# A change to a kernel

A Trainium2 kernel in Tile. Each change is traced through the code before it is run; then its result is given, and at the end why.

## The inputs

From the reference program:

~~~python
D_MODEL = 1024
BATCH = 1
SEQ = 256
DEPTH = 2
D_RNN = 1024
RNN_BLOCKS = 16
RNN_BLOCK = D_RNN // RNN_BLOCKS
CONV_A = 4
LRU_C = 8.0
HEAD_DIM = 64
ATTN_GROUPS = ((128, 1), (512, 4), (2048, 16))
N_GROUPS = len(ATTN_GROUPS)
HEADS_PER_GROUP = 4
N_ATTN_HEADS = N_GROUPS * HEADS_PER_GROUP
D_ATTN = N_ATTN_HEADS * HEAD_DIM
D_ATTN_OUT = HEADS_PER_GROUP * HEAD_DIM
ROT_DIM = HEAD_DIM // 4
ROPE_THETA = 500000.0
Q_BLOCK = 128
RWKV_HEAD = 64
D_RWKV = 1024
N_RWKV_HEADS = D_RWKV // RWKV_HEAD
DECAY_LORA = 64
AAA_LORA = 64
GATE_LORA = 128
MV_LORA = 32
RWKV_GN_EPS = 64e-5
N_SHIFT = 3 * D_RWKV + DECAY_LORA + AAA_LORA + GATE_LORA
N_BRANCH = 3
IN_SPLITS = (D_RNN, D_RNN, D_ATTN, D_ATTN, D_ATTN, N_SHIFT, N_BRANCH * D_MODEL)
N_IN = sum(IN_SPLITS)
RWKV_SPLITS = (D_RWKV, D_RWKV, D_RWKV, DECAY_LORA, AAA_LORA, GATE_LORA)
D_FF = 2816
CONV_F = 3
ALPHA = (2 * DEPTH) ** 0.25
BETA = (8 * DEPTH) ** -0.25
LN_EPS = 1e-5
~~~

The reference program's inputs, by name, type and shape:

~~~text
x: float32 [1, 256, 1024]
c: float32 [1, 1024]
positions: int32 [1, 256]
mod_w: float32 [2, 1024, 6144]
mod_b: float32 [2, 6144]
w_in: float32 [2, 1024, 10752]
w_in_vres: float32 [1, 1024, 32]
conv_a_w: float32 [2, 4, 1024]
conv_a_b: float32 [2, 1024]
lru_wa: float32 [2, 16, 64, 64]
lru_ba: float32 [2, 1024]
lru_wx: float32 [2, 16, 64, 64]
lru_bx: float32 [2, 1024]
lru_lambda: float32 [2, 1024]
rwkv_mu: float32 [2, 3328]
mu_vres: float32 [1, 32]
w0: float32 [2, 1024]
w2: float32 [2, 64, 1024]
a0: float32 [2, 1024]
a2: float32 [2, 64, 1024]
g2: float32 [2, 128, 1024]
v0: float32 [1, 1024]
v2: float32 [1, 32, 1024]
k_k: float32 [2, 1024]
k_a: float32 [2, 1024]
r_k: float32 [2, 16, 64]
ln_x_w: float32 [2, 1024]
ln_x_b: float32 [2, 1024]
proj_a: float32 [2, 1024, 1024]
proj_b: float32 [2, 256, 1024]
proj_c: float32 [2, 1024, 1024]
w_o: float32 [2, 1024, 1024]
ln1_w: float32 [2, 1024]
ln1_b: float32 [2, 1024]
ffn_up: float32 [2, 1024, 5632]
ffn_conv_w: float32 [2, 3, 5632]
ffn_conv_b: float32 [2, 5632]
ffn_down: float32 [2, 2816, 1024]
ln2_w: float32 [2, 1024]
ln2_b: float32 [2, 1024]
~~~

## The kernel

This version passes the check below. Parts that the changes do not touch are left out, as marked.

~~~python
import math
from contextlib import ExitStack
import numpy as np
import concourse.bass as bass
import concourse.tile as tile
from concourse import mybir
from concourse._compat import with_exitstack
import concourse._compat as _compat
def _quiet(msg, *args, **kwargs):
    pass
_compat.warn_once_per_call_stack = _quiet
_compat.log.warn_once_per_call_stack = _quiet
try:
    bass.log.warn_once_per_call_stack = _quiet
except Exception:
    pass
F32 = mybir.dt.float32
F32R = mybir.dt.float32r
I32 = mybir.dt.int32
AF = mybir.ActivationFunctionType
OP = mybir.AluOpType
AX = mybir.AxisListType
PSUM = bass.MemoryType.PSUM
DRAM = bass.MemoryType.DRAM
S = 256
D = 1024
L = 2
NFF = 22
ALPHA = (2 * L) ** 0.25
KAPPA = math.exp(-0.5)
NEG = -1e30
_PCOLS = [("conv_w", 32), ("conv_b", 8), ("ba", 8), ("bx", 8), ("lam", 8), ("mu", 26), ("w0", 8), ("a0", 8),
          ("k_k", 8), ("k_a", 8), ("r_k", 8), ("lnx_w", 8), ("lnx_b", 8), ("ln1_w", 8), ("ln1_b", 8),
          ("fw", 132), ("fb", 44), ("ln2_w", 8), ("ln2_b", 8), ("mod_b", 48), ("v0", 8), ("mu_v", 1)]
_POFF = {}
# ... lines 36 to 39 left out
NPC = _n
DEBUG = None
WB = 3
TRACE = None
NW = 4
NS2 = 54
NT1 = 16
_TABLES = {AF.Exp: ("exp", "lnexp"), AF.Ln: ("lnexp",), AF.Tanh: ("exp", "gelu", "silu"), AF.Sqrt: ("sqrt",),
           AF.Silu: ("silu",), AF.Gelu_apprx_tanh: ("gelu",), AF.Sin: ("silu",)}
class Flow:
    LAT = 0.2
    SLACK = 3.0
    class Stream:
        def __init__(self, name, gen, prio):
            self.name, self.gen, self.prio = name, gen, prio
            self.dep = self.end = 0.0
            self.wait = None
    def __init__(self):
        self.t = {"PE": 0.0, "ACT": 0.0, "DVE": 0.0, "POOL": 0.0}
        self.done, self.side, self.dense = {}, [], None
        self.cur = self.Stream("", None, 0)
        self.tables = None
    def charge(self, eng, us):
        c = self.cur
        self.t[eng] = max(self.t[eng], c.dep) + us
        c.end = max(c.end, self.t[eng])
    def table(self, func):
        need = _TABLES.get(func)
        if need is not None and self.tables not in need:
            self.tables = need[0]
            self.t["ACT"] += 1.3
    def sync(self, us=0.0):
        self.cur.dep = max(self.cur.dep, self.cur.end + self.LAT + us)
    def mark(self, *key):
        self.done[key] = self.cur.end
    def spawn(self, name, gen, prio):
        s = self.Stream(name, gen, prio)
        s.dep = s.end = self.cur.end
        self.side.append(s)
        self.side.sort(key=lambda z: z.prio)
    def ready(self, s):
        if s.wait is not None:
            if s.wait not in self.done:
                return None
            s.dep = max(s.dep, self.done[s.wait] + self.LAT)
            s.wait = None
        return s.dep
    def step(self, s):
# ... lines 88 to 94 left out
        except StopIteration:
            self.mark(*s.name)
            if s is self.dense:
                self.dense = None
            else:
                self.side.remove(s)
        self.cur = old
    def run(self, gen):
        self.dense = self.Stream(("dense",), gen, 9)
        while self.dense is not None or self.side:
# ... lines 105 to 107 left out
            for s in self.side:
# ... lines 109 to 113 left out
                deps.append((max(d, now), s))
            else:
                s = self.dense
                d = self.ready(s) if s is not None else None
                if d is None or d > now:
                    if d is not None:
# ... lines 120 to 123 left out
class Eng:
    def __init__(self, eng, key, flow):
        self.eng, self.key, self.flow = eng, key, flow
    def __getattr__(self, name):
        f = getattr(self.eng, name)
        def call(*a, **k):
            r = f(*a, **k)
            if TRACE is not None:
                TRACE.append((r.ins.name, self.key))
            o = a[0] if a else k["out"]
            n = 1
            for d in o.shape[1:]:
# ... lines 136 to 143 left out
            elif self.key == "DVE":
                us = 0.08 + 1.04e-3 * n
            else:
                us = 0.1 + 2e-3 * n
            self.flow.charge(self.key, us)
# ... lines 149 to 153 left out
def hybrid_kernel(ctx: ExitStack, tc: tile.TileContext, x, c, positions, mod_w, w_in, w_qkv, w_vres, lru, lora, g2w,
                  v2w, params, w_pa, w_pb, w_pc, w_o, w_up, w_dn, out):
    nc = tc.nc
    fl = Flow()
    V, SC, G, T = Eng(nc.vector, "DVE", fl), Eng(nc.scalar, "ACT", fl), Eng(nc.gpsimd, "POOL", fl), Eng(nc.tensor, "PE", fl)
    const = ctx.enter_context(tc.tile_pool(name="const", bufs=1))
    sb = ctx.enter_context(tc.tile_pool(name="sb", bufs=1))
    wp = ctx.enter_context(tc.tile_pool(name="wp", bufs=3))
    pm = ctx.enter_context(tc.tile_pool(name="pm", bufs=3, space=PSUM))
    px = ctx.enter_context(tc.tile_pool(name="px", bufs=3, space=PSUM))
    dram = ctx.enter_context(tc.tile_pool(name="dram", bufs=2, space=DRAM))
    ctx.enter_context(tc.manual_schedule())
    def mmt():
        return pm.tile([128, 512], F32, name="mm")
    def aux():
        return px.tile([128, 512], F32, name="aux")
    def faux():
        return px.tile([128, 512], F32, name="faux", bufs=2)
    def s2(shape, name, dtype=F32):
        return sb.tile(shape, dtype, name=name, tag="s2", bufs=NS2)
    def t1(shape, name, dtype=F32):
        return sb.tile(shape, dtype, name=name, tag="t1", bufs=NT1)
    def preload():
        nc.scalar.preload_act_table_set("natural_log_exp_and_others")
        fl.table(AF.Ln)
    def flat(t):
        return t.rearrange("p a t -> p (a t)")
    def rows(p):
        return slice(64 * p, 64 * p + 64)
    def c4(t):
        return t.rearrange("p (c t) -> p c t", c=4)
    def par(l, name, i, n=1, rows=128):
        o = _POFF[name] + i
        return P[l][:rows, o:o + n]
    def xs(X, t):
        return X[t // 2][:, t % 2]
    def load_x(src):
        X = [s2([128, 2, S], f"X{i}") for i in range(4)]
        for i in range(4):
            nc.sync.dma_start(X[i], src[:, 2 * i:2 * i + 2])
        return X
    pending, flying = [], []
    wlist, wstate = [], {"dma": 0, "prep": 0, "take": 0, "used": 0}
    wtiles, wready = {}, {}
    def w_dma():
        i = wstate["dma"]
        src, n = wlist[i]
        w = wp.tile([128, 1024], F32, name="w32", bufs=NW)
        nc.sync.dma_start(w[:, :n], src)
        wtiles[i] = w
        wstate["dma"] += 1
    def w_prep():
# ... lines 206 to 211 left out
        hi = wp.tile([128, 1024], F32R, name="whi", bufs=WB)
        lo = wp.tile([128, 1024], F32R, name="wlo", bufs=WB)
# ... lines 214 to 219 left out
    def w_load():
        while wstate["dma"] < min(wstate["prep"] + NW - (len(flying) or bool(pending)), len(wlist)):
            w_dma()
    def more():
        w_load()
        while wstate["prep"] < min(wstate["used"] + WB, len(wlist)):
            if wstate["prep"] == wstate["dma"]:
                w_load()
            w_prep()
    def take():
        more()
        i = wstate["take"]
        wstate["take"] += 1
        fl.cur.dep = wready.pop(i)
        return wtiles.pop(i)
    def used():
        wstate["used"] += 1
    s_bc = const.tile([128, D], F32, name="s_bc")
    nc.sync.dma_start(s_bc, bass.AP(tensor=c.tensor, offset=c.offset, ap=[[0, 128], [1, D]]))
    P = []
    for l in range(L):
        p = const.tile([128, NPC], F32, name=f"par{l}")
        nc.gpsimd.dma_start(p, params[l])
        P.append(p)
    pos = const.tile([128, 2], I32, name="pos")
    nc.gpsimd.dma_start(pos, positions)
    modv = [const.tile([128, 48], F32, name=f"modv{l}") for l in range(L)]
    zero = const.tile([128, 1], F32, name="zero")
# ... lines 248 to 250 left out
    for l in range(L):
        b = const.tile([128, 48], F32, name=f"modb{l}")
# ... lines 253 to 257 left out
    def mod_dma(l, n):
        w = wp.tile([128, 1024], F32, name="w32", bufs=NW)
        nc.sync.dma_start(w, mod_w[l, n])
        return w
    def mod_dot(l, n, w):
        V.tensor_tensor_reduce(w, w, s_bc, 0.5 if n // 8 == 2 else 1.0, modb[l][:, n:n + 1], OP.mult, OP.add,
                               modv[l][:, n:n + 1])
    def tick():
        if flying:
            mod_dot(*flying.pop(0))
        if pending and wstate["dma"] - wstate["prep"] + len(flying) < NW:
            k = pending.pop(0)
            flying.append((*k, mod_dma(*k)))
    def new_h():
        return (sb.tile([128, 8, S], F32R, name="hh"), sb.tile([128, 8, S], F32R, name="hl"))
    def split(hi, lo, src):
        SC.activation(hi, src, AF.Copy)
        fl.sync()
        V.tensor_tensor(lo, src, hi.bitcast(F32), OP.subtract)
    def split_h(hh, hl, t, src, sc, bi):
        h = t1([128, S], "h32")
        G.tensor_scalar(h, src, sc, bi, OP.mult, OP.add)
        SC.activation(hh[:, t], src, AF.Identity, scale=sc, bias=bi)
        fl.sync()
        V.tensor_tensor(hl[:, t], h, hh[:, t].bitcast(F32), OP.subtract)
    H = {}
    def start():
        X = None
        order = [n for t in range(8) for n in (t, 8 + t)]
        ws = [mod_dma(0, n) for n in order[:2]]
        X = load_x(x)
        ws += [mod_dma(0, n) for n in order[2:4]]
        H[0, 0] = new_h()
        for i, n in enumerate(order):
            mod_dot(0, n, ws.pop(0))
            if i + 4 < 16:
                ws.append(mod_dma(0, order[i + 4]))
            else:
                w_dma()
            if n >= 8:
                t = n - 8
                split_h(*H[0, 0], t, xs(X, t), modv[0][:, n:n + 1], modv[0][:, t:t + 1])
    K = {}
    def consts_a():
        ident = const.tile([128, 128], F32, name="ident")
# ... lines 303 to 305 left out
        maskA = const.tile([128, 128], F32, name="maskA")
# ... lines 307 to 313 left out
        ones_d = const.tile([128, 128], F32, name="ones_d")
        V.memset(ones_d, 1.0 / D)
        blk1 = const.tile([128, 128], F32, name="blk1")
        blkm = const.tile([128, 128], F32, name="blkm")
        blkc = const.tile([128, 128], F32, name="blkc")
# ... lines 319 to 323 left out
        epsc = const.tile([128, 3], F32, name="epsc")
# ... lines 325 to 327 left out
        mb0 = const.tile([128, 1], F32, name="mb0")
# ... lines 329 to 331 left out
        pi = const.tile([128, 1], I32, name="pi")
        G.iota(pi, pattern=[[0, 1]], base=0, channel_multiplier=1)
        V.tensor_scalar(pi, pi, 3, None, OP.bitwise_and)
        pf = const.tile([128, 1], F32, name="pf")
# ... lines 336 to 338 left out
        eye4 = const.tile([128, 8, 32], F32, name="eye4")
# ... lines 340 to 342 left out
        for l in range(L):
            o = const.tile([128, 27], F32, name=f"omu{l}")
# ... lines 345 to 347 left out
            for nm in ("w0", "a0", "v0", "ba", "bx", "k_a"):
                o = const.tile([128, 8], F32, name=f"h_{nm}{l}")
                V.tensor_scalar(o, par(l, nm, 0, 8), 0.5, None, OP.mult)
                K[nm, l] = o
            o = const.tile([128, 8], F32, name=f"omka{l}")
            V.tensor_scalar(o, K["k_a", l], -1.0, 1.0, OP.mult, OP.add)
            K["omka", l] = o
    def consts_b():
        am = [const.tile([128, 3, 128], F32, name=f"am{i}") for i in range(2)]
# ... lines 357 to 374 left out
        posf = const.tile([128, 2], F32, name="posf")
        V.tensor_copy(posf, pos)
        invf = const.tile([128, 8], F32, name="invf")
# ... lines 378 to 381 left out
        ang = const.tile([128, 2, 8], F32, name="ang")
# ... lines 383 to 385 left out
        TWO_PI = 2 * math.pi
# ... lines 387 to 389 left out
        for name, shift in (("cos", 0.25), ("sin", 0.0)):
            n = const.tile([128, 2, 8], F32, name="n" + name)
            r = const.tile([128, 2, 8], F32, name="t" + name)
# ... lines 393 to 400 left out
            PI = 3.1415925
# ... lines 402 to 407 left out
        for l in range(L):
            lam = par(l, "lam", 0, 8)
            t = const.tile([128, 6, 8], F32, name=f"sp{l}")
# ... lines 411 to 432 left out
            yield
    jobs = []
    def job(srcs, body, pre=None, mod=None):
        wlist.extend(srcs)
        jobs.append((body, pre, mod))
    def dense():
        for body, pre, mod in jobs:
            if pre is not None:
                pre()
            yield from body()
            if mod is not None:
                if mod != "":
                    pending.append(mod)
                tick()
    def mm3(ps, W, act, koff, k0, nk, n0, width, first, last, need=None):
        hi, lo = W
        for k in range(nk):
            if need is not None and (*need, k) not in fl.done:
                yield (*need, k)
            ah, al = act(k0 + k)
            o = (koff + k) * width + n0
            wh, wl = hi[:, o:o + 128], lo[:, o:o + 128]
            T.matmul(ps, wh, ah, start=first and k == 0, stop=False)
            T.matmul(ps, wh, al, start=False, stop=False)
            T.matmul(ps, wl, ah, start=False, stop=last and k == nk - 1)
            yield
    def after_pe():
        fl.cur.dep = fl.cur.end = fl.t["PE"]
    def feat(src, act, post, pre=None, need=None, mod=None, hneed=None):
        def body():
            for z in need or ():
                if z not in fl.done:
                    yield z
            W = take()
            ps = mmt()[:, :S]
            yield from mm3(ps, W, act, 0, 0, 8, 0, 128, True, True, hneed)
            used()
            after_pe()
            post(ps)
        job([(src, 1024)], body, pre, mod)
    def pairs(ls):
        return lambda k: (ls()[k // 2][0][:, k % 2], ls()[k // 2][1][:, k % 2])
    v_first = dram.tile([4, 128, 2, S], F32, name="v_first", bufs=1)
    Xs = {}
    def layer(l):
        E = {}
        def act1(k):
            hh, hl = H[l, 0]
            return hh[:, k], hl[:, k]
        def act2(k):
            hh, hl = H[l, 1]
            return hh[:, k], hl[:, k]
        def shifted(dst, ps, mu_ap, om_ap, rows=128):
            SC.activation(dst, ps[:rows], AF.Identity, scale=om_ap)
            fl.sync()
            V.scalar_tensor_tensor(dst[:, 1:], ps[:rows, :S - 1], mu_ap, dst[:, 1:], OP.mult, OP.add)
        def loras():
            def post_l(ps):
                zl = sb.tile([128, S], F32, name="zl")
                shifted(zl, ps, par(l, "mu", 24), K["omu", l][:, 24:25])
                fl.sync()
                SC.activation(zl[0:64], zl[0:64], AF.Tanh)
                E["zl"] = zl
                fl.mark("zl", l)
            def post_g(ps):
                zg = sb.tile([128, S], F32, name="zg")
                shifted(zg, ps, par(l, "mu", 25), K["omu", l][:, 25:26])
                fl.sync()
                SC.activation(zg, zg, AF.Tanh, scale=0.5)
                fl.sync()
                V.tensor_scalar(zg, zg, 0.5, 0.5, OP.mult, OP.add)
                E["zg"] = zg
# ... lines 505 to 507 left out
            if l:
                def body():
                    hi, lo = take()
                    ps = mmt()[0:32, :S]
                    for k in range(8):
                        ah, al = act1(k)
                        wh, wl = hi[:, 32 * k:32 * k + 32], lo[:, 32 * k:32 * k + 32]
                        T.matmul(ps, wh, ah, start=k == 0, stop=False)
                        T.matmul(ps, wh, al, start=False, stop=False)
                        T.matmul(ps, wl, ah, start=False, stop=k == 7)
                        yield
                    used()
                    after_pe()
                    zv = sb.tile([32, S], F32, name="zv")
                    shifted(zv, ps, par(l, "mu_v", 0, rows=32), K["omu", l][:32, 26:27], rows=32)
                    E["zv"] = zv
                    fl.mark("zv", l)
                job([(w_vres, 256)], body)
        def zc(qt, need=None):
            for off, nm_ in ((8, "k"), (0, "r"), (16, "v")):
                for k in range(2):
                    i = off + 2 * qt + k
                    def post(ps, i=i, k=k, nm_=nm_):
                        if k == 0:
                            E[nm_, qt] = s2([128, 2, S], nm_)
                        shifted(E[nm_, qt][:, k], ps, par(l, "mu", i), K["omu", l][:, i:i + 1])
                        fl.mark(nm_, l, qt, k)
                        if l == 0 and nm_ == "v" and k == 1:
                            nc.gpsimd.dma_start(v_first[qt], E["v", qt])
                    feat(w_in[l, 16 + i], act1, post, need=need)
        def branch_c(qt):
            ident, blk1, epsc = K["ident"], K["blk1"], K["epsc"]
# ... lines 540 to 551 left out
            for w_ in range(2):
# ... lines 553 to 557 left out
                for j in range(2):
                    T0 = 2 * qt + j
                    if w_ == 0:
                        SC.activation(cum[:, j, :, 1:], c4(ps[:, S * j:S * j + S]), AF.Tanh, scale=0.5,
                                      bias=K["w0", l][:, T0:T0 + 1])
                    else:
                        SC.activation(a_[:, j], ps[:, S * j:S * j + S], AF.Tanh, scale=0.5, bias=K["a0", l][:, T0:T0 + 1])
                yield
# ... lines 566 to 588 left out
            ce = sb.tile([128, 2, 4], F32, name="ce", bufs=4)
            V.tensor_copy(ce, cum[:, :, :, 64])
            BK = [s2([128, 4, 2, 64], f"BK{j}") for j in range(2)]
            KR = [s2([128, 4, 2, 64], f"KR{j}") for j in range(2)]
# ... lines 593 to 627 left out
            UV = [s2([128, 4, 2, 64], f"UV{p}") for p in range(2)]
# ... lines 629 to 649 left out
            AL = [s2([128, 4, 2, 64], f"AL{p}") for p in range(2)]
            AR = [s2([128, 4, 2, 64], f"AR{p}") for p in range(2)]
# ... lines 652 to 666 left out
            D1 = dram.tile([4, 8, 32, 32], F32, name="D1")
# ... lines 668 to 677 left out
            KB = [s2([128, 2, 4, 64], f"KB{p}") for p in range(2)]
# ... lines 679 to 690 left out
            NP = sb.tile([128, 32, 32], F32, name="NP", bufs=1)
# ... lines 692 to 695 left out
            VS = t1([128, 8, 32], "VS")
# ... lines 697 to 718 left out
            XT = s2([128, 8, 64], "XT")
# ... lines 720 to 744 left out
            Y = s2([128, 2, S], "Y")
            Sp = None
            def bank():
                return aux().rearrange("p (j i) -> p j i", j=8)[:, :2]
            for c_ in range(4):
# ... lines 750 to 757 left out
                R = t1([128, 2, 64], "R")
# ... lines 759 to 769 left out
                if c_ < 3:
# ... lines 771 to 775 left out
                    if c_:
                        V.tensor_tensor(Sn, Sp, ce[:, :, c_:c_ + 1].to_broadcast([128, 2, 64]), OP.mult)
                        fl.sync()
                        V.tensor_tensor(Sn, Sn, ps, OP.add)
                    else:
                        fl.sync()
                        V.tensor_copy(Sn, ps)
# ... lines 783 to 820 left out
        def qkv():
            for j in range(9):
                kind, g = divmod(j, 3)
                def body(j=j, kind=kind):
                    ps = mmt()
                    Ws = [take(), take()]
                    hh, hl = H[l, 0]
                    for tk in range(2):
                        po = ps[:, S * tk:S * tk + S]
                        for kk in range(8):
                            (hi, lo), k = Ws[kk // 4], kk % 4
                            wh, wl = hi[:, 256 * k:256 * k + 256], lo[:, 256 * k:256 * k + 256]
                            ah, al = hh[:, kk, 128 * tk:128 * tk + 128], hl[:, kk, 128 * tk:128 * tk + 128]
                            T.matmul(po, ah, wh, start=kk == 0, stop=False)
                            T.matmul(po, ah, wl, start=False, stop=False)
                            T.matmul(po, al, wh, start=False, stop=kk == 7)
                            yield
                            if tk and k == 3:
                                used()
                                more()
                    after_pe()
                    t = s2([128, 2, 4, 64], ("q", "k", "v")[kind] + "t")
                    SC.activation(t.rearrange("p a h d -> p (a h d)"), ps, AF.Copy, scale=0.125 if kind == 0 else 1.0)
                    E["qkv", j] = t
                    fl.mark("qkv", l, j)
                job([(w_qkv[l, 2 * j], 1024), (w_qkv[l, 2 * j + 1], 1024)], body)
        def rotary():
            yield ("consts",)
            for j in range(6):
# ... lines 850 to 854 left out
                rt = sb.tile([128, 4, 2, 4, 8], F32, name="rt", bufs=1)
# ... lines 856 to 866 left out
                fl.sync()
                tr = s2([128, 2, 2, 128], "qT" if j < 3 else "kT")
                SC.activation(tr, pt, AF.Copy)
                E["T", j] = tr
            yield ("qkv", l, 8)
            E["yb"] = s2([128, 2, 4, 64], "yb")
            E["den"] = sb.tile([128, 2, 4, 4], F32, name="den")
# ... lines 874 to 888 left out
        def attn(a):
            den, yb = E["den"], E["yb"]
            for h in (2 * a, 2 * a + 1):
                r0 = 64 * (h % 2)
                for tt_ in range(2):
                    keys = [0] if tt_ == 0 else [0, 1]
                    scs = []
                    nm = sb.tile([128, 3], F32, name="nm", bufs=4)
                    for i, sk in enumerate(keys):
# ... lines 898 to 903 left out
                        V.tensor_tensor_reduce(sc.rearrange("p g s -> p (g s)"), ps[:, :384],
                                               K["am"][0 if sk == tt_ else 1].rearrange("p g s -> p (g s)"), 1.0, NEG,
                                               OP.add, OP.max, nm[:, i:i + 1])
                        scs.append(sc)
                        yield
                    if len(keys) == 2:
                        V.tensor_tensor(nm[:, 0:1], nm[:, 0:1], nm[:, 1:2], OP.max)
                    V.tensor_scalar(nm[:, 2:3], nm[:, 0:1], -1.0, None, OP.mult)
# ... lines 912 to 917 left out
                    for i, sk in enumerate(keys):
# ... lines 919 to 924 left out
                        if i == 0:
                            if len(keys) == 2:
                                V.tensor_tensor(den[:, tt_, h, 0:1], den[:, tt_, h, 0:1], den[:, tt_, h, 1:2], OP.add)
                            V.reciprocal(den[:, tt_, h, 2:3], den[:, tt_, h, 0:1])
                        yield
                    n = 0
                    for i, sk in enumerate(keys):
                        for g in range(3):
                            T.matmul(pt[:, 384:448], pTs[i][:, g], E["qkv", 6 + g][:, sk, h], start=n == 0,
                                     stop=n == 3 * len(keys) - 1)
                            n += 1
                    fl.sync()
                    V.tensor_scalar(yb[:, tt_, h], pt[:, 384:448], den[:, tt_, h, 2:3], None, OP.mult)
                    yield
        def lru_in(hf):
            for k in range(4):
                j = 4 * hf + k
                def post(ps, j=j, k=k):
                    if k % 2 == 0:
                        E["xc", hf, k // 2] = s2([128, 2, S], "xc")
                    x_ = E["xc", hf, k // 2][:, k % 2]
                    SC.activation(x_, ps, AF.Identity, scale=par(l, "conv_w", j), bias=par(l, "conv_b", j))
                    fl.sync()
                    for d in range(1, 4):
                        V.scalar_tensor_tensor(x_[:, d:], ps[:, :S - d], par(l, "conv_w", 8 * d + j), x_[:, d:],
                                               OP.mult, OP.add)
                    fl.mark("xa", l, hf, k)
                feat(w_in[l, j], act1, post, need=[("B", l)] if k == 0 and hf == 0 else None)
            for k in range(4):
                def post(ps, k=k):
                    if k % 2 == 0:
                        E["ge", hf, k // 2] = s2([128, 2, S], "ge")
                    SC.activation(E["ge", hf, k // 2][:, k % 2], ps, AF.Gelu_apprx_tanh)
                    fl.mark("ga", l, hf, k)
                feat(w_in[l, 8 + 4 * hf + k], act1, post)
# ... lines 960 to 962 left out
            w = [s2([128, 2, 2, 128], "wg") for _ in range(2)]
            for q in range(2):
                G.memset(w[q], 0.0)
                for k in range(2):
                    for p in range(2):
                        nc.sync.dma_start(w[q][64 * p:64 * p + 64, :, k, 64 * p:64 * p + 64],
                                          lru[l, k, p, :, 4 * hf + 2 * q:4 * hf + 2 * q + 2])
            def pair(name):
                return [s2([128, 2, S], name) for _ in range(2)]
            cc, z = K["sp", l]
            rr, ii, tt = pair("rr"), pair("ii"), pair("tt")
            for k in range(4):
                yield ("xa", l, hf, k)
                j = 4 * hf + k
                q, e = k // 2, k % 2
                xc = E["xc", hf, q]
                pr = faux()
                T.matmul(pr[:, :S], w[q][:, e, 0], xc[:, e], start=True, stop=True)
                T.matmul(pr[:, S:], w[q][:, e, 1], xc[:, e], start=True, stop=True)
                fl.sync()
                SC.activation(rr[q][:, e], pr[:, :S], AF.Tanh, scale=0.5, bias=K["ba", l][:, j:j + 1])
                SC.activation(ii[q][:, e], pr[:, S:], AF.Tanh, scale=0.5, bias=K["bx", l][:, j:j + 1])
                SC.activation(tt[q][:, e], rr[q][:, e], AF.Tanh, scale=z[:, j:j + 1], bias=z[:, j:j + 1])
                yield
                V.scalar_tensor_tensor(ii[q][:, e], ii[q][:, e], 1.0, xc[:, e], OP.add, OP.mult)
            for k in range(4):
                j = 4 * hf + k
                SC.activation(rr[k // 2][:, k % 2], rr[k // 2][:, k % 2], AF.Exp, scale=cc[:, j:j + 1], bias=cc[:, j:j + 1])
            yield
            for q in range(2):
                a2 = s2([128, 2, S], "a2")
                SC.activation(a2, rr[q], AF.Square)
                fl.sync()
                V.scalar_tensor_tensor(tt[q], a2, 1.0, tt[q], OP.add, OP.mult)
                yield
            for q in range(2):
                SC.activation(tt[q], tt[q], AF.Sqrt, scale=0.25)
            yield
            for q in range(2):
                xc = E["xc", hf, q]
                V.tensor_tensor(ii[q], ii[q], tt[q], OP.mult)
                for e in range(2):
                    V.tensor_tensor_scan(xc[:, e], rr[q][:, e], ii[q][:, e], 0.0, OP.mult, OP.add)
                yield
            for q in range(2):
                yield ("ga", l, hf, 2 * q + 1)
                ge, xc = E["ge", hf, q], E["xc", hf, q]
                V.tensor_tensor(ge, ge, xc, OP.mult)
                yield
                yah, yal = s2([128, 2, S], "yah", F32R), s2([128, 2, S], "yal", F32R)
                split(yah, yal, ge)
                E.setdefault("yA", []).append((yah, yal))
                yield
        def branch_a_all():
            for hf in range(2):
                yield from branch_a(hf)
        first, last = 1, 2
        E["mhl"] = []
        def gate_job(br, n, mod):
            def post(ps):
                gs = t1([128, S], "gs")
                SC.activation(gs, ps, AF.Tanh, scale=0.5)
                E["gs", br, n] = gs
            feat(w_in[l, 42 + 8 * br + n], act1, post, mod=mod)
        def merge_add(br, n, pp):
            gs = E.pop(("gs", br, n))
            if br == first and n % 2 == 0:
                E["mg", n // 2] = s2([128, 2, S], "mg")
            g = E["mg", n // 2][:, n % 2]
            if br == first:
                V.scalar_tensor_tensor(g, gs, 1.0, pp, OP.add, OP.mult)
                return
            V.scalar_tensor_tensor(gs, gs, 1.0, pp, OP.add, OP.mult)
            def rest():
                V.tensor_tensor(g, g, gs, OP.add)
                yield
                if br == last:
                    if n % 2 == 0:
                        E["mhl"].append((s2([128, 2, S], "mh", F32R), s2([128, 2, S], "ml", F32R)))
                    mh, ml = E["mhl"][n // 2]
                    split(mh[:, n % 2], ml[:, n % 2], g)
                    fl.mark("m", l, n)
            fl.spawn(("mrg", l, br, n), rest(), 0)
        def proj_job(br, n, wd, need, mod):
            ls = {0: lambda: E["yA"], 2: lambda: E["ycs"]}[br]
            feat(wd[l, n], pairs(ls), lambda ps: merge_add(br, n, ps), need=need, mod=mod)
        def pb_job(i, mod):
            def body():
                if ("B", l) not in fl.done:
                    yield ("B", l)
                W = take()
                for n in range(4 * i, 4 * i + 4):
                    ps = mmt()[:, :S]
                    yield from mm3(ps, W, pairs(lambda: E["yB"]), 0, 0, 2, 128 * (n % 4), 512, True, True)
                    if n % 4 == 3:
                        used()
                    after_pe()
                    merge_add(1, n, ps)
            job([(w_pb[l, i], 1024)], body, mod=mod)
        def yc_split():
            E["ycs"] = []
            for n in range(4):
                yield ("C", l, n)
                E["ycs"].append((s2([128, 2, S], "ych", F32R), s2([128, 2, S], "ycl", F32R)))
                split(*E["ycs"][-1], E["yc", n])
                yield
        class Stats:
            def __init__(self):
                self.sm = t1([128, S], "lsum")
                self.sq = t1([128, S], "lsq")
                self.ps = aux()
        def residual(key, t, ps, gt):
            if t == 0:
                E["st", key] = Stats()
            st, X = E["st", key], Xs[l]
            xt = xs(X, t)
            V.scalar_tensor_tensor(xt, ps, modv[l][:, gt * 8 + t:gt * 8 + t + 1], xt, OP.mult, OP.add)
            def rest():
                ones_d = K["ones_d"]
                if t == 0:
                    SC.activation(st.sq, xt, AF.Square)
                    return
                q = t1([128, S], "sqt")
                SC.activation(q, xt, AF.Square)
                if t < 7:
                    V.tensor_tensor(st.sm, xs(X, 0) if t == 1 else st.sm, xt, OP.add)
                    yield
                    V.tensor_tensor(st.sq, st.sq, q, OP.add)
                else:
                    T.matmul(st.ps[:, :S], ones_d, st.sm, start=True, stop=False)
                    T.matmul(st.ps[:, :S], ones_d, xt, start=False, stop=True)
                    T.matmul(st.ps[:, S:], ones_d, st.sq, start=True, stop=False)
                    T.matmul(st.ps[:, S:], ones_d, q, start=False, stop=True)
            fl.spawn(("res", key, l, t), rest(), 0)
        def norm_cols(wn, bn, nl, sh, sc):
            t = const.tile([128, 4, 8], F32, name=f"nc{l}{wn}")
            w, b = par(l, wn, 0, 8), par(l, bn, 0, 8)
            m = modv[nl]
            V.tensor_tensor(t[:, 0], w, m[:, 8 * sc:8 * sc + 8], OP.mult)
            V.tensor_tensor(t[:, 1], b, m[:, 8 * sc:8 * sc + 8], OP.mult)
            V.tensor_tensor(t[:, 1], t[:, 1], m[:, 8 * sh:8 * sh + 8], OP.add)
            V.tensor_scalar(t[:, 2], w, ALPHA, None, OP.mult)
            V.tensor_scalar(t[:, 3], b, ALPHA, None, OP.mult)
            return t
        def layer_norm(key, wn, bn, nxt, sh=0, sc=0):
            cols = norm_cols(wn, bn, nxt[0], sh, sc) if nxt else None
            yield ("res", key, l, 0)
            preload()
            yield ("res", key, l, 7)
            st, X = E["st", key], Xs[l]
            m2 = t1([128, S], "m2")
            SC.activation(m2, st.ps[:, :S], AF.Square)
            rs = t1([128, S], "rs")
            V.tensor_tensor(xs(X, 0), xs(X, 0), st.ps[:, :S], OP.subtract)
            fl.sync()
            V.tensor_tensor(rs, st.ps[:, S:], m2, OP.subtract)
            fl.sync()
            SC.activation(rs, rs, AF.Ln, bias=K["epsc"][:, 0:1])
            SC.activation(rs, rs, AF.Exp, scale=-0.5)
            for t in range(1, 4):
                V.tensor_tensor(xs(X, t), xs(X, t), st.ps[:, :S], OP.subtract)
            yield
            if nxt:
                H[nxt] = new_h()
            for t in range(8):
                xt = xs(X, t)
                V.tensor_tensor(xt, xt, rs, OP.mult)
                if t + 4 < 8:
                    V.tensor_tensor(xs(X, t + 4), xs(X, t + 4), st.ps[:, :S], OP.subtract)
                if nxt:
                    split_h(*H[nxt], t, xt, cols[:, 0, t:t + 1], cols[:, 1, t:t + 1])
                    fl.mark("h", *nxt, t)
                else:
                    SC.activation(xt, xt, AF.Identity, scale=par(l, wn, t), bias=par(l, bn, t))
                    nc.sync.dma_start(out[:, t], xt)
                yield
            if nxt:
                for t in range(8):
                    xt = xs(X, t)
                    SC.activation(xt, xt, AF.Identity, scale=cols[:, 2, t:t + 1], bias=cols[:, 3, t:t + 1])
                    yield
                if key == 1:
                    Xs["xd"] = xd = dram.tile([128, 8, S], F32, name="xd", bufs=1)
                    for i in range(4):
                        nc.gpsimd.dma_start(xd[:, 2 * i:2 * i + 2], X[i])
        def out_proj():
            def pre():
                Xs[l] = load_x(x if l == 0 else Xs["xd"])
            def scale():
                if l == 0:
                    for t in range(8):
                        SC.activation(xs(Xs[l], t), xs(Xs[l], t), AF.Copy, scale=ALPHA)
                        yield
            for n in range(8):
                def pre_n(n=n):
                    if n == 0:
                        fl.spawn(("xscale", l), scale(), 3)
                    if n == 6:
                        fl.spawn(("ln", l, 0), layer_norm(0, "ln1_w", "ln1_b", (l, 1), 3, 4), 1)
                feat(w_o[l, n], pairs(lambda: E["mhl"]), lambda ps, n=n: residual(0, n, ps, 2), pre=pre_n,
                     need=[("m", l, 7)])
            return pre
        def ffn():
            acts = []
            def up(ps, j, e):
                i = 2 * j + e
                u = t1([128, S], f"u{e}")
                E["u", e] = u
                SC.activation(u, ps, AF.Identity, scale=par(l, "fw", i), bias=par(l, "fb", i))
                fl.sync()
                for d in range(1, 3):
                    V.scalar_tensor_tensor(u[:, d:], ps[:, :S - d], par(l, "fw", 44 * d + i), u[:, d:], OP.mult, OP.add)
                if e == 0:
                    return
                u0 = E["u", 0]
                def rest():
                    SC.activation(u0, u0, AF.Silu)
                    yield
                    V.tensor_tensor(u0, u0, u, OP.mult)
                    yield
                    if j % 2 == 0:
                        acts.append((s2([128, 2, S], "fah", F32R), s2([128, 2, S], "fal", F32R)))
                    split(acts[j // 2][0][:, j % 2], acts[j // 2][1][:, j % 2], u0)
                fl.spawn(("up", l, j), rest(), 0)
            def group():
                Ws, pss = [], []
                for e in range(2):
                    Ws.append(take())
                    pss.append(mmt()[:, :S])
                gens = [mm3(pss[e], Ws[e], act2, 0, 0, 8, 0, 128, True, True, ("h", l, 1)) for e in range(2)]
                live = list(gens)
                while live:
                    for g in list(live):
                        try:
                            r = next(g)
                            while r is not None:
                                yield r
                                r = next(g)
                            yield
                        except StopIteration:
                            live.remove(g)
                used()
                used()
                after_pe()
                for e in range(2):
                    up(pss[e], 0, e)
            job([(w_up[l, 0], 1024), (w_up[l, 1], 1024)], group)
            for j in range(1, NFF):
                for e in range(2):
                    feat(w_up[l, 2 * j + e], act2, lambda ps, j=j, e=e: up(ps, j, e))
            for n in range(8):
                def body(n=n):
                    if n == 0:
                        yield ("up", l, NFF - 1)
                        if l + 1 < L:
                            pending.extend((l + 1, i) for i in range(16))
                    if n == 6:
                        if l + 1 < L:
                            fl.spawn(("ln", l, 1), layer_norm(1, "ln2_w", "ln2_b", (l + 1, 0), 0, 1), 1)
                        else:
                            fl.spawn(("ln", l, 1), layer_norm(1, "ln2_w", "ln2_b", None), 1)
                    ps = mmt()[:, :S]
                    k0 = 0
                    for nk in (8, 8, 6):
                        W = take()
                        yield from mm3(ps, W, pairs(lambda: acts), 0, k0, nk, 0, 128, k0 == 0, k0 + nk == NFF)
                        k0 += nk
                        used()
                        tick()
                    after_pe()
                    residual(1, n, ps, 5)
                job([(w_dn[l, n, :, 0:1024], 1024), (w_dn[l, n, :, 1024:2048], 1024), (w_dn[l, n, :, 2048:2816], 768)], body)
        def spawn_c(qt):
            fl.spawn(("C", l, qt), branch_c(qt), 1)
        def spawn_b():
            fl.spawn(("B", l), rotary(), 2)
        def spawn_a():
            fl.spawn(("A", l), branch_a_all(), 3)
        n0 = len(jobs)
        loras()
        zc(0)
        zc(1)
        n1 = len(jobs)
        qkv()
        zc(2)
        zc(3)
        n2 = len(jobs)
        lru_in(0)
        lru_in(1)
        cols = [(l, n) for n in range(16, 48)]
        for i in range(2):
            for n in range(4 * i, 4 * i + 4):
                gate_job(1, n, cols.pop(0))
            pb_job(i, None)
        for n in range(8):
            gate_job(0, n, cols.pop(0))
            proj_job(0, n, w_pa, [("A", l)], cols.pop(0))
        n3 = len(jobs)
        def m0_done():
            fl.mark("m0", l)
            fl.spawn(("ycs", l), yc_split(), 1)
        gate_job(2, 0, cols.pop(0))
        for n in range(8):
            if n < 7:
                gate_job(2, n + 1, cols.pop(0))
            proj_job(2, n, w_pc, [("ycs", l)], "")
        n4 = len(jobs)
        load = out_proj()
        for qt in range(4):
            hook(n0, lambda qt=qt: spawn_c(qt))
        hook(n1, spawn_b)
        hook(n2 - 6, spawn_a)
        hook(n3, m0_done)
        hook(n4 - 3, load)
        ffn()
    def hook(i, f):
        body, pre, mod = jobs[i]
        def both():
            if pre is not None:
                pre()
            f()
        jobs[i] = (body, both, mod)
    for l in range(L):
        layer(l)
    fl.cur.end = 0.0
    start()
    consts_a()
    for t in range(8):
        fl.done["h", 0, 0, t] = 0.0
    fl.t = dict.fromkeys(fl.t, 0.0)
    fl.spawn(("consts",), consts_b(), 2)
    fl.run(dense())
def _feat(w):
    l, k, n = w.shape
    return w.reshape(l, k // 128, 128, n // 128, 128).transpose(0, 3, 2, 1, 4).reshape(l, n // 128, 128, k)
def _cols(v):
    return v.reshape(-1, 128).T
def _arrays(x, c, positions, mod_w, mod_b, w_in, w_in_vres, conv_a_w, conv_a_b, lru_wa, lru_ba, lru_wx, lru_bx,
            lru_lambda, rwkv_mu, mu_vres, w0, w2, a0, a2, g2, v0, v2, k_k, k_a, r_k, ln_x_w, ln_x_b, proj_a, proj_b,
            proj_c, w_o, ln1_w, ln1_b, ffn_up, ffn_conv_w, ffn_conv_b, ffn_down, ln2_w, ln2_b):
    o = {}
    o["x"] = x[0].T.reshape(8, 128, S).transpose(1, 0, 2)
    o["c"] = c
    o["positions"] = positions.reshape(2, 128).T
    o["mod_w"] = mod_w.transpose(0, 2, 1).reshape(L, 48, 128, D)
    o["w_in"] = _feat(np.concatenate([w_in[:, :, :2048], w_in[:, :, 4352:]], axis=2))
    q = w_in[:, :, 2048:4352].reshape(L, 2, 4, 128, 9, 256)
    o["w_qkv"] = q.transpose(0, 4, 1, 3, 2, 5).reshape(L, 18, 128, 1024)
    o["w_vres"] = w_in_vres[0].reshape(8, 128, 32).transpose(1, 0, 2).reshape(128, 256)
    lr = np.stack([lru_wa, lru_wx], axis=1).reshape(L, 2, 8, 2, 64, 64)
    o["lru"] = lr.transpose(0, 1, 3, 4, 2, 5)
    o["lora"] = np.concatenate([w2, a2], axis=1)
    o["g2w"] = g2
    o["v2w"] = v2[0]
    perm = np.arange(44).reshape(2, 22).T.reshape(-1)
    rows = []
    for l in range(L):
        mv = np.zeros((128, 1), np.float32)
        mv[:32, 0] = mu_vres[0]
        d = {"conv_w": _cols(conv_a_w[l]), "conv_b": _cols(conv_a_b[l]), "ba": _cols(lru_ba[l]), "bx": _cols(lru_bx[l]),
             "lam": _cols(lru_lambda[l]), "mu": _cols(rwkv_mu[l]), "w0": _cols(w0[l]), "a0": _cols(a0[l]),
             "k_k": _cols(k_k[l]), "k_a": _cols(k_a[l]), "r_k": _cols(r_k[l]), "lnx_w": _cols(ln_x_w[l]),
             "lnx_b": _cols(ln_x_b[l]), "ln1_w": _cols(ln1_w[l]), "ln1_b": _cols(ln1_b[l]),
             "fw": np.concatenate([_cols(ffn_conv_w[l, j])[:, perm] for j in range(3)], axis=1),
             "fb": _cols(ffn_conv_b[l])[:, perm], "ln2_w": _cols(ln2_w[l]), "ln2_b": _cols(ln2_b[l]),
             "mod_b": _cols(mod_b[l]), "v0": _cols(v0[0]), "mu_v": mv}
        rows.append(np.concatenate([d[k] for k, _ in _PCOLS], axis=1))
    o["params"] = np.stack(rows)
    o["w_pa"] = _feat(proj_a)
    o["w_pb"] = proj_b.reshape(L, 2, 128, 2, 512).transpose(0, 3, 2, 1, 4).reshape(L, 2, 128, 1024)
    o["w_pc"] = _feat(proj_c)
    o["w_o"] = _feat(w_o)
    o["w_up"] = _feat(ffn_up)[:, perm]
    o["w_dn"] = _feat(ffn_down)
    return {k: np.ascontiguousarray(v) for k, v in o.items()}
_ORDER = ["x", "c", "positions", "mod_w", "w_in", "w_qkv", "w_vres", "lru", "lora", "g2w", "v2w", "params", "w_pa",
          "w_pb", "w_pc", "w_o", "w_up", "w_dn"]
def kernel(**inputs):
    import concourse.bacc as _bacc
    from concourse.bass_utils import run_bass_kernel_spmd as _run
    host = _arrays(**{k: np.asarray(v) for k, v in inputs.items()})
    nc = _bacc.Bacc("TRN2", target_bir_lowering=False, num_devices=1)
    arrays, args = {}, []
    for name in _ORDER:
        a = host[name]
        arrays[f"in_{name}_dram"] = a
        args.append(nc.dram_tensor(f"in_{name}_dram", a.shape, mybir.dt.from_np(a.dtype), kind="ExternalInput").ap())
    args.append(nc.dram_tensor("out_0_dram", (128, 8, S), F32, kind="ExternalOutput").ap())
    with tile.TileContext(nc) as tc:
        hybrid_kernel(tc, *args)
    r = _run(nc, [arrays], core_ids=[0])
    got = r.results[0]["out_0_dram"]
    return np.ascontiguousarray(got.transpose(1, 0, 2).reshape(D, S).T)[None]
~~~

## The check

Each version is built for the chip and then run in the instruction-level simulator with its race detector on. The run must end, and the outputs must be finite and agree with the reference within bounds. A version can fail by a data race, a semaphore race, a deadlock, NaN or inf, wrong values, a read of memory that it has not written, or a refusal by the build. The simulator fills memory that was never written with NaN and refuses most reads of bytes that still belong to an earlier tile. Tile gives a tile its slot at its first write; tiles of one tag take their slots in the order in which the code first writes them, while other ready work may be reordered; a deadlock over slots is found when the kernel is built.

## Change 1, to the kernel above

~~~diff
--- before.py
+++ after.py
@@ -1160,7 +1160,7 @@
                     if n == 6:
                         fl.spawn(("ln", l, 0), layer_norm(0, "ln1_w", "ln1_b", (l, 1), 3, 4), 1)
                 feat(w_o[l, n], pairs(lambda: E["mhl"]), lambda ps, n=n: residual(0, n, ps, 2), pre=pre_n,
-                     need=[("m", l, 7)])
+                     need=[("m", l, 7)], mod="")
             return pre
         def ffn():
             acts = []
@@ -1214,8 +1214,6 @@
                 def body(n=n):
                     if n == 0:
                         yield ("up", l, NFF - 1)
-                        if l + 1 < L:
-                            pending.extend((l + 1, i) for i in range(16))
                     if n == 6:
                         if l + 1 < L:
                             fl.spawn(("ln", l, 1), layer_norm(1, "ln2_w", "ln2_b", (l + 1, 0), 0, 1), 1)
@@ -1228,7 +1226,6 @@
                         yield from mm3(ps, W, pairs(lambda: acts), 0, k0, nk, 0, 128, k0 == 0, k0 + nk == NFF)
                         k0 += nk
                         used()
-                        tick()
                     after_pe()
                     residual(1, n, ps, 5)
                 job([(w_dn[l, n, :, 0:1024], 1024), (w_dn[l, n, :, 1024:2048], 1024), (w_dn[l, n, :, 2048:2816], 768)], body)
@@ -1249,24 +1246,30 @@
         n2 = len(jobs)
         lru_in(0)
         lru_in(1)
-        cols = [(l, n) for n in range(16, 48)]
         for i in range(2):
             for n in range(4 * i, 4 * i + 4):
-                gate_job(1, n, cols.pop(0))
+                gate_job(1, n, None)
             pb_job(i, None)
         for n in range(8):
-            gate_job(0, n, cols.pop(0))
-            proj_job(0, n, w_pa, [("A", l)], cols.pop(0))
+            gate_job(0, n, None)
+            proj_job(0, n, w_pa, [("A", l)], None)
         n3 = len(jobs)
         def m0_done():
             fl.mark("m0", l)
             fl.spawn(("ycs", l), yc_split(), 1)
-        gate_job(2, 0, cols.pop(0))
+        gate_job(2, 0, None)
         for n in range(8):
             if n < 7:
-                gate_job(2, n + 1, cols.pop(0))
-            proj_job(2, n, w_pc, [("ycs", l)], "")
+                gate_job(2, n + 1, None)
+            proj_job(2, n, w_pc, [("ycs", l)], None)
         n4 = len(jobs)
+        cols = [(l, n) for n in range(16, 48)]
+        if l + 1 < L:
+            cols += [(l + 1, n) for n in range(16)]
+        for i in range(n1, n4):
+            body, pre, _ = jobs[i]
+            k, e = divmod((i + 1 - n1) * len(cols), n4 - n1)
+            jobs[i] = (body, pre, cols[k - 1] if e < len(cols) else "")
         load = out_proj()
         for qt in range(4):
             hook(n0, lambda qt=qt: spawn_c(qt))
~~~

### Trace

1. Hunks in order.
- Hunk 1: the eight `out_proj` jobs get `mod=""`, so each calls `tick()` with nothing appended.
- Hunk 2: `ffn` no longer extends `pending` with `(l + 1, 0..15)`.
- Hunk 3: the `tick()` after each weight block of the down projection goes.
- Hunk 4: gate and projection jobs get `None`. Afterwards `jobs[n1:n4]` is rewritten with mods spread over it. For layer 0, `cols` also holds `(1, 0..15)`. What moves is when `w32` slots (tag of 4) and columns of `modv` are written; no shape, pool or PSUM bank changes.

2. Does every column get exactly one job?
- Job counts: `qkv` 9, `zc(2)` and `zc(3)` 6 each, so n2 = n1+21. `lru_in` twice gives 16, branch 1 gives 8+2, branch 0 gives 16, so n3 = n1+63. The last block has 1+7+8 = 16, so n4 = n1+79.
- Layer 0 has 48 columns. With m = i+1-n1: m=1 gives (0,48), and 48 < 48 is false, so `""`. m=2 gives 96 = 79+17, k=1, so `cols[0]`. m=3 gives 144, (1,65), `""`. m=4 gives 192, (2,34), `cols[1]`. A middle one, m=40, is 1920 = 24*79+24, so `cols[23]`. m=79 gives (48,0), so `cols[47]`.
- The quotient rises by one exactly when the remainder is below the increment, so k takes 1..48 once each. `cols[-1]` would need k=0 with e < 48, but m=1 has e=48 (32 in layer 1, also not below 32). No column is missed or doubled.
- Layer 1 has 32 columns, and m=79 again ends at k=32, e=0.

3. Does the rewrite lose anything of a job? `body, pre, _ = jobs[i]` keeps `body` and `pre`. The hooks at n0, n1, n2-6, n3 and n4-3 are installed after it, and `hook` copies `mod`. The new locals `body`, `pre`, `k`, `e` belong to `layer`; the printed nested functions bind their own `k`, `e`, `pre` and `cols`. The stored tuple is a value, not a late-bound name.

4. Can a column stay in `pending` or `flying` when the ticks stop? After layer 0's out projection no tick comes until layer 1, and `tick` is the only caller of `mod_dot` past `start`.
- One tick dots the flying tile, then launches one if `wstate["dma"] - wstate["prep"] + len(flying) < NW`, where flying is then 0. So it needs dma-prep of at most 3.
- With something flying or pending, `w_load` stops at prep+3. With neither, it may reach prep+4. In a `feat` job following another `feat`, `take` calls `more`, which loads first and then prepares one block because `used` rose, leaving at most 3.
- The first `feat` after `qkv` is different: `qkv` already ran `more()` after its last `used()`, so nothing is prepared in its `take`, and dma-prep can be 4 if nothing flies or pends. A launch is then refused for that tick. The next job prepares a block (4 to 3), and with `pending` nonempty nothing refills past 3, so its tick launches.
- That is a lag of about one tick. There are 79 ticks for 48 items, then 8 more. At m=79 `cols[47]` is appended; it is launched there or within a couple of ticks, and dotted on the next. The eight `mod=""` ticks cover it.

5. Are columns written in the code before they are read?
- `residual(0, n, ps, 2)` reads columns 16..23, which are `cols[0..7]`, launched by about m=14 in layer 0.
- `norm_cols` for the first norm reads 24..39, `cols[8..23]`, launched by about m=40 in layer 0. In layer 1, `cols[23]` comes at m=60 (60*32 = 24*79+24). The norm is spawned at n==6 of out projection.
- `residual(1, n, ps, 5)` reads 40..47: `cols[24..31]`, at latest m=79 in layer 1, dotted during out projection, before any down job.
- Layer 1's columns 0..15 are read by `norm_cols` at the spawn in down job n==6 of layer 0, after all ticks of step 4. Layer 1's own jobs read the H made there.
The dots therefore precede their readers in emitted order, so Tile records true write-then-read dependencies.

6. Do the dots use right values? `mod_dot` picks scale 0.5 only for `n // 8 == 2`; 0..15 take 1.0 in either layer. Its bias is `modb[l]`, filled for both layers before any job (part of that loop is left out). `modv[1]` is allocated at the top, and nothing reads those columns earlier, so writing them early overwrites nothing.

7. Could five `w32` tiles be outstanding and lock the tag? `flying` is popped before append, so it holds at most 1. `tick` launches only at dma-prep of at most 3, total 4. Then `w_load` allows 4-1 = 3 weight tiles, total 4. With no flying or pending, four weight tiles and none flying. A fifth first write always follows in the code the reader that frees a slot: `w_prep` or `mod_dot`. `w_prep` is partly left out, but its call sites are unchanged. `more()` inside `qkv` now runs with something flying; diff 3, prepare to 2, load to 3, prepare to 2 — within the count. If prep reaches dma, `w_load` can still add, as 4-1 is positive.

8. Removed ticks in the down jobs: what waits go with them? None is explicit; they only retired moduli. With `pending` and `flying` empty there, `w_load` prefetches four tiles, as it already may. In layer 1 the removed ticks would have found at most leftovers, and step 4 clears those.

9. Queue order: mod DMAs are issued from `nc.sync`, as weights are. `load_x` at n4-3 may wait for `s2` slots on that queue and hold later mod DMAs back; those slots are freed by readers emitted earlier, which do not need the later mod DMAs. The Trainium skill's DMA page makes the completion semaphore, not the queue, what shows that data has landed; here Tile places that wait between the DMA and `mod_dot`.

10. Does the changed VectorE load change side-stream order enough to exhaust `s2` (54) or `t1` (16)? Emission order follows the `Flow` clocks. Sixteen dots of about 1.15 us move from layer 0's FFN into the branch phase, and others move earlier into `qkv`. Consumers such as `branch_c` may shift relative to dense jobs. Emission points of `step`, `run` and `branch_c` are partly left out, so the peak cannot be formed. Gates `("B", l)`, `("A", l)` and `("ycs", l)` still hold back the dense stream, bounding the drift. This stays the open risk.

11. Weighing: coverage, order, slot count and readers all close. The riskiest new access is layer 0's second norm reading `modv[1]` columns 0..15, closed by the `mod=""` ticks together with k=48 at m=79. The remaining doubt is a slot deadlock through the altered interleaving. The forecast is that the version passes.

Verdict before the run: it passes the check (chance of passing: 83 in 100).

### Result

The version passed the check.

## Why change 1 passed

A near version read memory that it had not written, or went out of bounds:

~~~text
RuntimeError: Attempt to read data for sbuf tensor modv1_83 (id: 11) accessed memory that's partially uninitialized
~~~

From that version to this one:

~~~diff
--- before.py
+++ after.py
@@ -1161,5 +1161,5 @@
                         fl.spawn(("ln", l, 0), layer_norm(0, "ln1_w", "ln1_b", (l, 1), 3, 4), 1)
                 feat(w_o[l, n], pairs(lambda: E["mhl"]), lambda ps, n=n: residual(0, n, ps, 2), pre=pre_n,
-                     need=[("m", l, 7)])
+                     need=[("m", l, 7)], mod="")
             return pre
         def ffn():
~~~

The weak place is the end of the moved stream. `tick` dots the tile launched on an earlier tick, so an item appended at a tick is dotted on the next one at the soonest. The last spread job (m=79) has k=48, e=0. It appends `cols[47]`, which in layer 0 is `(1, 15)`. The removed `tick()` in the down jobs used to provide later ticks. Now `mod=""` on the eight `out_proj` jobs provides them, before `layer_norm(1, "ln2_w", "ln2_b", (l + 1, 0), 0, 1)` is spawned at down job n==6.

The near version lacks only `mod=""`. Its next tick comes in layer 1's job at n1, after that spawn. The dot for column 15 would then be emitted after `norm_cols` has read `m[:, 8 * sc:8 * sc + 8]`, columns 8..15 for sc=1. The message names `modv1_83` as partially uninitialized. It does not name the reader, but this read is the likely one.

Rule, from the code: an item needs at least one further tick before its reader is emitted. From the message: reading an unwritten column is refused. Layer 1's column 47, read by `residual(1, n, ps, 5)`, depends on the same eight ticks, though no run shows that.

On a chip. No chip run of this version is shown, and a pass in the simulator leaves that open.

The trace in hindsight. The forecast was right. Step 4 decided it: the last item is appended at m=79, and "The eight `mod=""` ticks cover it"; the near version's message confirms that dependence.

Recounts agree: 9+6+6=21 jobs to n2, then 16, 10 and 16 reach 63, and 16 more reach 79. 40*48 = 24*79+24 = 1920, and 60*32 gives the same 1920. Dma-prep plus `flying` stays within `NW` = 4.

Step 9's claim that slots are "freed by readers emitted earlier" and step 10's `s2` and `t1` peaks rested on left-out lines. The pass settles both for this schedule in the build and the simulator only.

To carry over. When a software-pipelined stream (launch on one tick, consume on the next) is moved to other jobs, check that enough ticks follow the last append, before the first reader of the last item is emitted.
